# A change to a kernel

A Trainium2 kernel in raw Bass. Each change is traced through the code before it is run; then its result is given, and at the end why.

## The inputs

From the reference program:

~~~python
D_MODEL = 2048
BATCH = 1
SEQ = 512
DEPTH = 1
DN_HEADS = 8
DN_HEAD_DIM = 128
DN_WIDTH = DN_HEADS * DN_HEAD_DIM
CONV_WIDTH = 4
CHUNK = 64
DA_HEADS = 4
DA_HEAD_DIM = 128
DA_V_DIM = 2 * DA_HEAD_DIM
DA_QK_WIDTH = DA_HEADS * 2 * DA_HEAD_DIM
DA_WIDTH = DA_HEADS * DA_V_DIM
Q_BLOCK = 128
D_MIX = DN_WIDTH + DA_WIDTH
OFF_DN_QKV = 0
OFF_DN_Z = OFF_DN_QKV + 3 * DN_WIDTH
OFF_DN_B = OFF_DN_Z + DN_WIDTH
OFF_DN_A = OFF_DN_B + DN_HEADS
OFF_DA_Q = OFF_DN_A + DN_HEADS
OFF_DA_K = OFF_DA_Q + DA_QK_WIDTH
OFF_DA_V = OFF_DA_K + DA_QK_WIDTH
D_IN = OFF_DA_V + DA_WIDTH
D_FF = (((8 * D_MODEL + 2) // 3 + 255) // 256) * 256
EPS = 1e-6
kernel_name = "hymba_gdn_diffattn_alibi_swiglu"
_drawn_inputs = setup_inputs
def setup_inputs(seed: int = 0) -> dict:
    key = jax.random.key(seed)
    ks = jax.random.split(key, 20)
    f32 = jnp.float32
    L = DEPTH
    def nrm(k, shape, scale):
        return jax.random.normal(k, shape, f32) * scale
    dt = jnp.exp(jax.random.uniform(ks[5], (L, DN_HEADS), f32, math.log(1e-3), math.log(1e-1)))
    return {
        "x": nrm(ks[0], (BATCH, SEQ, D_MODEL), 1.0),
        "attn_norm_w": 1.0 + nrm(ks[1], (L, D_MODEL), 0.02),
        "w_in": nrm(ks[2], (L, D_MODEL, D_IN), D_MODEL ** -0.5),
        "conv_w": nrm(ks[3], (L, CONV_WIDTH, 3 * DN_WIDTH), CONV_WIDTH ** -0.5),
        "a_log": jnp.log(jax.random.uniform(ks[4], (L, DN_HEADS), f32, 1.0, 16.0)),
        "dt_bias": dt + jnp.log(-jnp.expm1(-dt)),
        "dn_norm_w": 1.0 + nrm(ks[6], (L, DN_HEAD_DIM), 0.02),
        "lam_q1": nrm(ks[7], (L, DA_HEAD_DIM), 0.1),
        "lam_k1": nrm(ks[8], (L, DA_HEAD_DIM), 0.1),
        "lam_q2": nrm(ks[9], (L, DA_HEAD_DIM), 0.1),
        "lam_k2": nrm(ks[10], (L, DA_HEAD_DIM), 0.1),
        "da_norm_w": 1.0 + nrm(ks[11], (L, DA_V_DIM), 0.02),
        "w_out": nrm(ks[12], (L, D_MIX, D_MODEL), D_MIX ** -0.5),
        "ffn_norm_w": 1.0 + nrm(ks[13], (L, D_MODEL), 0.02),
        "w_gate": nrm(ks[14], (L, D_MODEL, D_FF), D_MODEL ** -0.5),
        "w_up": nrm(ks[15], (L, D_MODEL, D_FF), D_MODEL ** -0.5),
        "w_down": nrm(ks[16], (L, D_FF, D_MODEL), D_FF ** -0.5),
        "final_norm_w": 1.0 + nrm(ks[17], (D_MODEL,), 0.02),
    }
def setup_inputs(seed=0):
    import zlib
    import numpy as np
    out = dict(_drawn_inputs(seed))
    spreads = {}
    factors = {'dn_norm_w': 7.511,
     'lam_k1': 3.54,
     'lam_q2': 3.453,
     'da_norm_w': 5.502,
     'ffn_norm_w': 4.393,
     'final_norm_w': 2.827}
    for name, (base, spread) in spreads.items():
        noise = np.random.default_rng([zlib.crc32(name.encode()), seed]).standard_normal(out[name].shape)
        drawn = base * np.exp(spread * noise) if base else spread * noise
        out[name] = __import__('jax').numpy.asarray(drawn.astype(out[name].dtype))
    for name, factor in factors.items():
        out[name] = (out[name] * factor).astype(out[name].dtype)
    return out
~~~

## The kernel

This version passes the check below. Parts that the changes do not touch are left out, as marked.

~~~python
import math
from contextlib import ExitStack
import concourse.bass as bass
from concourse import mybir
F32 = mybir.dt.float32
F32R = mybir.dt.float32r
ACT = mybir.ActivationFunctionType
ALU = mybir.AluOpType
AX = mybir.AxisListType
P = 128
T = 512
D = 2048
TB = T // P
KT = D // P
DN_HEADS, DA_HEADS = 8, 4
TAPS = 4
D_FF = 5632
# ... lines 18 to 23 left out
EPS = 1e-6
# ... lines 25 to 28 left out
SLOTS = 4
LEAD = 3
CHUNKS = 4
FF_GROUPS = D_FF // (4 * P)
U_HEADS = 1
U_ATT = U_HEADS + 4 * DN_HEADS
U_OUT = U_ATT + 6 * DA_HEADS
# ... lines 36 to 45 left out
DN_DVE = (["k", "q", "columns", "gaps", "gap_end", "decay_mask", "decay_beta", "m", "a",
# ... lines 47 to 53 stand in the diff
AT_ACT = (["v0", "v1"] + [f"exp{i}" for i in range(8)] + [f"p{k}" for k in range(TB)]
          + ["square0", "square1", "log", "rstd"])
AT_DVE = (["bias"] + [s for i in range(8) for s in (f"score{i}", f"max{i}")] + ["rsum", "rsum_lam"]
          + [s for q in range(TB) for s in (f"p_low{q}", f"p{q}")] + ["o0", "o1"])
PT_OFF = [sum(TB - i for i in range(k)) * P for k in range(TB)]
# ... lines 59 to 66 left out
def build(nc, x, attn_norm_w, w_in, conv_w, a_log, dt_bias, dn_norm_w, lam_q1, lam_k1, lam_q2, lam_k2,
          da_norm_w, w_out, ffn_norm_w, w_gate, w_up, w_down, final_norm_w, out):
    stack = ExitStack()
    def sb(name, shape, dt=F32, where=stack):
        return where.enter_context(nc.sbuf_tensor(name, shape, dt))
    def sem(name):
        return stack.enter_context(nc.semaphore(name))
    with stack:
        bank = [stack.enter_context(nc.psum_tensor(f"bank{i}", [P, 512], F32)) for i in range(8)]
# ... lines 76 to 78 left out
        h_high = sb("h_high", [P, KT, T], F32R)
        h_low = sb("h_low", [P, KT, T], F32R)
        x1 = sb("x1", [P, TB, D])
        mix = x1[:].rearrange("p t (k n) -> p (t k) n", n=T)
        ident = sb("ident", [P, P])
        ones = sb("ones", [P, P])
        part_sq = sb("part_sq", [P, TB, 4])
        ones_r = sb("ones_r", [P, P], F32R)
        small = sb("small", [P, 64])
        conv_rows = sb("conv_rows", [P, P])
        conv_t = sb("conv_t", [P, TAPS, 3, DN_HEADS])
# ... lines 90 to 96 left out
        sum_sq = small[:, 0:4]
        rstd_log = small[:, 4:8]
        rstd = small[:, 8:12]
# ... lines 100 to 124 left out
        level_m, mxs = sq, rs[:, 1, :]
        k_tiles = lambda view, a: view[:, a:a + 2, :]
        qk_sq = k_tiles(mix, 8)
        q_dec, k_dec, bv, m_t = (mix[:, k, :] for k in range(10, 14))
# ... lines 129 to 133 left out
        xi, yi = d("xi", [P, T]), d("yi", [P, T])
# ... lines 135 to 155 left out
        w_row = sb("w_row", [P, D], where=norms)
# ... lines 157 to 162 stand in the diff
        norms.enter_context(ffn)
        hid_high = sb("hid_high", [P, 4, T], F32R, where=ffn)
# ... lines 165 to 170 stand in the diff
        w_high_ready = sem("w_high_ready")
        w_low_ready = sem("w_low_ready")
        chunks_done = sem("chunks_done")
        x_landed = [sem(f"x_landed{t}") for t in range(TB)]
        row_landed = sem("row_landed")
        params_landed = sem("params_landed")
        const_step = sem("const_step")
        dve_const = sem("dve_const")
        norm_sq = sem("norm_sq")
        norm_log = sem("norm_log")
        norm_rstd = sem("norm_rstd")
        norm_sum = sem("norm_sum")
        norm_scaled = sem("norm_scaled")
        norm_diag = sem("norm_diag")
        out_scaled_act = sem("out_scaled_act")
        out_scaled = sem("out_scaled")
        norm_turned = sem("norm_turned")
        norm_high = sem("norm_high")
        norm_low = sem("norm_low")
# ... lines 190 to 193 left out
        param_turned = sem("param_turned")
        conv_ready = sem("conv_ready")
# ... lines 196 to 211 left out
        dn_pe, dn_act, dn_dve, dn_pool = sem("dn_pe"), sem("dn_act"), sem("dn_dve"), sem("dn_pool")
        at_pe, at_act, at_dve = sem("at_pe"), sem("at_act"), sem("at_dve")
        mix_high = sem("mix_high")
        mix_low = sem("mix_low")
        out_added = sem("out_added")
# ... lines 217 to 220 left out
        stored = sem("stored")
# ... lines 222 to 225 left out
            return {"q": 0, "k": DN_WIDTH, "v": 2 * DN_WIDTH, "z": OFF_Z}[kind] + head * P
# ... lines 227 to 232 stand in the diff
            base, i, per = span
            return scale * (base + j) + plus + i * (per * scale)
        def last_halves(span, j):
            return isinstance(span[1], int) and count(span, j + LEAD) >= HALVES
        def half_done(eng, span, j):
            eng.wait_ge(chunks_done, count(span, j + 1, CHUNKS))
        def chunk_done(eng, span, j, c):
            eng.wait_ge(chunks_done, count(span, j, CHUNKS, c + 1))
        S_HEADS = lambda h: (2 * U_HEADS, h, 8)
# ... lines 242 to 247 stand in the diff
        PARAMS = 16 * 10
        by_chunk = lambda t: t.rearrange("p (c i) -> p c i", c=TB)
        @block.sync
        def _(sp):
# ... lines 252 to 259 stand in the diff
                return view[:, :, bass.ds(col, P)]
            def load_head(h):
                for j, kind in enumerate("qkvz"):
# ... lines 263 to 272 left out
                load(u + 1, 1 - U_FF % 2, columns(up_v, n * (4 * P) + fb * P))
# ... lines 274 to 279 stand in the diff
                load_head(h)
            with sp.Fori(0, DA_HEADS) as n:
# ... lines 282 to 287 left out
            with sp.Fori(1, FF_GROUPS) as n:
# ... lines 289 to 291 left out
                for fb in range(1, 4):
# ... lines 293 to 303 stand in the diff
            def const(ins):
# ... lines 305 to 331 left out
            def squares(h):
# ... lines 333 to 337 left out
                pool.tensor_tensor(qk_low[:], qk_sq, qk_high[:].bitcast(F32), ALU.subtract).then_inc(qk_low_ready, 1)
            def head_levels(h):
                pool.wait_ge(dn_dve, after(DN_DVE, h, "m"))
                pool.tensor_tensor(by_chunk(level_m[:, 0, :]), by_chunk(m_t), mask(0), ALU.mult).then_inc(dn_pool, 1)
# ... lines 342 to 348 stand in the diff
                        pool.wait_ge(dn_pool, after(DN_POOL, h, "y0"))
                    pool.tensor_tensor(by_chunk(level_m[:, l % 2, :]), by_chunk(m_t), mask(l), ALU.mult
# ... lines 351 to 355 left out
            head_levels(DN_HEADS - 1)
# ... lines 357 to 375 stand in the diff
                act.dma_start(da_w[:, e:e + 1], da_norm_w[0, e * P:(e + 1) * P].rearrange("(c a) -> c a", a=1)
                              ).then_inc(params_landed, 16)
            for i, v in enumerate((lam_q1, lam_k1, lam_q2, lam_k2)):
                act.dma_start(lam_v[:, i, :], v[0:1, :].to_broadcast([P, P])).then_inc(params_landed, 16)
# ... lines 380 to 414 stand in the diff
            act.wait_ge(lam_step, 4)
            A(lam_exp, lam_dot, ACT.Exp).then_inc(lam_act, 1)
            act.wait_ge(params_landed, PARAMS)
            A(rate, alog_col, ACT.Exp).then_inc(lam_act, 1)
# ... lines 419 to 453 left out
            def dn(gap, h):
# ... lines 455 to 460 left out
                if gap == 2:
                    dve("gaps")
                    A(decay[:], decay[:], ACT.Exp).then_inc(dn_act, 1)
                    dve("gap_end")
                    A(q_dec, bank[4][:], ACT.Exp).then_inc(dn_act, 1)
                    A(ends[:, 1, :], ends[:, 0, :], ACT.Exp).then_inc(dn_act, 1)
# ... lines 467 to 473 stand in the diff
                        A(v_new[:, c % 2, :], bank[6][:, c * P:(c + 1) * P], ACT.Copy).then_inc(dn_act, 1)
                if gap == 29:
                    pe("o3")
                    A(sq[:, 0, :], bank[3][:], ACT.Square).then_inc(dn_act, 1)
# ... lines 478 to 512 left out
            def att(gap, n):
                def pe(name):
                    act.wait_ge(at_pe, after(AT_PE, n, name))
                if gap == 0:
                    for e in range(2):
                        pe(f"v_turn{e}")
                        A(v_tok[:, :, e * P:(e + 1) * P], bank[2 + e][:].rearrange("p (b c) -> p b c", b=TB), ACT.Copy
                          ).then_inc(at_act, 1)
                for i, (m, qb) in enumerate(SC):
                    if gap == 2 + 2 * i:
                        act.wait_ge(at_dve, after(AT_DVE, n, f"max{i}"))
                        e = ex[:, m, ex_block(qb)]
                        A(e, e, ACT.Exp, bias=neg_max[:, i:i + 1], accum_out=row_sum[:, i:i + 1]).then_inc(at_act, 1)
                for k in range(TB):
                    if gap == 22 + 2 * k:
                        pe(f"p_turn{k}")
                        w = (TB - k) * P
                        A(p_t[:, PT_OFF[k]:PT_OFF[k] + w], bank[2 + k % 2][:, 0:w], ACT.Copy).then_inc(at_act, 1)
                if gap == 31:
                    for e in range(2):
                        pe(f"pv{e}")
                        A(att_sq[:, e, :], bank[4 + e][:], ACT.Square).then_inc(at_act, 1)
                if gap == 33:
                    pe("squares")
                    A(att_rs[:, 0, :], bank[2][:], ACT.Ln, scale=1.0 / (2 * P), bias=EPS).then_inc(at_act, 1)
                    act.wait_ge(at_act, after(AT_ACT, n, "log"))
                    A(att_rs[:, 1, :], att_rs[:, 0, :], ACT.Exp, scale=-0.5).then_inc(at_act, 1)
            def head_window(h, before):
                span = S_HEADS(h)
                for gap in range(8 * CHUNKS):
                    if gap % CHUNKS == 0:
                        high(span, gap // CHUNKS)
# ... lines 545 to 551 stand in the diff
                        if gap == 3:
                            z_out(before)
# ... lines 554 to 591 left out
            with act.Fori(1, DA_HEADS) as n:
                att_window(n, n - 1)
# ... lines 594 to 606 stand in the diff
                    for e in range(2):
                        act.wait_ge(at_dve, after(AT_DVE, DA_HEADS - 1, f"o{e}"))
# ... lines 609 to 621 stand in the diff
                    act.wait_ge(hid_ready, 4 * n + fb - 1)
                A(gate_act[:, fb % 2, :], bank[2 + 2 * (fb % 2)][:], ACT.Silu).then_inc(gate_ready, 1)
            def hidden_high(n, fb):
                act.wait_ge(hid_ready, 4 * n + fb + 1)
                A(hid_high[:, fb, :], hidden[:, fb % 2, :], ACT.Copy).then_inc(hid_high_ready, 1)
# ... lines 627 to 648 left out
                        hidden_high(n, (j - 12) // 4)
# ... lines 650 to 664 stand in the diff
            def low(span, j):
                if last_halves(span, j):
                    return
                s = span[0] + j + LEAD
                dve.wait_ge(w_high_ready, count(span, j + LEAD + 1))
                V.tensor_tensor(w_low[:, s % SLOTS, :], raw[:, (s // 2) % 2, (s % 2) * HALF:(s % 2 + 1) * HALF],
                                w_high[:, s % SLOTS, :].bitcast(F32), ALU.subtract).then_inc(w_low_ready, 1)
# ... lines 672 to 677 left out
            def times_row(r, t, cols_of):
                V.tensor_tensor(xn[:, t, cols_of], x1[:, t, cols_of], w_row[:, cols_of], ALU.mult).then_inc(norm_scaled, 1)
            def diagonals(r, pair):
# ... lines 681 to 689 stand in the diff
                    for g in range(4):
                        dve.wait_ge(norm_high, 16 * r + 4 * t + g + 1)
                        at = (slice(None), slice(4 * g, 4 * g + 4), slice(t * P, (t + 1) * P))
# ... lines 693 to 705 left out
            for i in range(2):
                V.tensor_tensor(lam_v[:, 2 * i, :], lam_v[:, 2 * i, :], lam_v[:, 2 * i + 1, :], ALU.mult).then_inc(lam_step, 1)
                dve.wait_ge(lam_step, 2 * i + 1)
                V.tensor_reduce(lam_dot[:, i:i + 1], lam_v[:, 2 * i, :], AX.X, ALU.add).then_inc(lam_step, 1)
            dve.wait_ge(lam_act, 1)
# ... lines 711 to 718 stand in the diff
                if isinstance(h, int):
                    dve.wait_ge(conv_ready, 1)
# ... lines 721 to 777 left out
            def dn(gap, h):
# ... lines 779 to 827 left out
                for l in range(1, 7):
                    if gap == 6 + 2 * l:
                        if l < 6:
                            pe(f"xmx{l}")
                            V.tensor_tensor(xi[:], xi[:], bank[4][:], ALU.subtract).then_inc(dn_dve, 1)
                        if l < 5:
                            own(f"x{l}")
# ... lines 835 to 841 stand in the diff
                        pe(f"ks{c}")
                        V.scalar_tensor_tensor(out=resid[:], in0=bank[2][:, at], scalar=nbg_col[:, c:c + 1], in1=bv[:, at],
                                               op0=ALU.mult, op1=ALU.add).then_inc(dn_dve, 1)
# ... lines 845 to 858 left out
            def att(gap, n):
# ... lines 860 to 891 left out
                if gap == 33:
                    act("rstd")
                    for e in range(2):
                        if isinstance(n, int):
                            to = att_o[:, e, :]
                        else:
                            to = mix[:, bass.ds(2 * n + DN_HEADS + e, 1), :].rearrange("p a n -> p (a n)")
                        V.scalar_tensor_tensor(out=to, in0=bank[4 + e][:], scalar=da_w[:, e:e + 1],
                                               in1=att_rs[:, 1, :], op0=ALU.mult, op1=ALU.mult).then_inc(at_dve, 1)
# ... lines 901 to 914 stand in the diff
                    if gap % CHUNKS == 1:
                        low(span, gap // CHUNKS)
# ... lines 917 to 923 left out
            def att_window(n, before):
                span = S_ATT(n)
                for gap in range(12 * CHUNKS):
# ... lines 927 to 931 left out
                    if gap % CHUNKS == 1:
                        low(span, gap // CHUNKS)
# ... lines 934 to 952 stand in the diff
                    for e in range(2):
                        dve.wait_ge(mix_high, 8 + e)
                        V.tensor_tensor(h_low[:, KT - 2 + e, :], att_o[:, e, :], h_high[:, KT - 2 + e, :].bitcast(F32),
# ... lines 956 to 974 stand in the diff
                V.tensor_tensor(hidden[:, fb % 2, :], gate_act[:, fb % 2, :], bank[3 + 2 * (fb % 2)][:], ALU.mult
# ... lines 976 to 1002 left out
            half_done(dve, S_END, -1)
            product(FF_GROUPS - 1, 3)
# ... lines 1005 to 1031 stand in the diff
            def turn(out_ap, in_ap, n=P):
                return nc.tensor.transpose(out_ap, in_ap, ident[0:n, 0:n])
            def three(out_ap, stat, mov, start, stop):
                M(out_ap, stat[0], mov[0], start=start, stop=False, skip_group_check=True)
                M(out_ap, stat[0], mov[1], start=False, stop=False, skip_group_check=True)
                return M(out_ap, stat[1], mov[0], start=False, stop=stop, skip_group_check=True)
# ... lines 1038 to 1041 left out
            def column_chunk(span, j, c, b, part):
# ... lines 1043 to 1045 left out
                for kk in (2 * c, 2 * c + 1):
                    k = 8 * part + kk
# ... lines 1048 to 1069 stand in the diff
                            at = slice((4 * g + k) * P, (4 * g + k + 1) * P)
# ... lines 1071 to 1079 stand in the diff
                    column_chunk((0, 0, 4), j, c, 0, j)
            def gates_turned():
                pe.wait_ge(ba_dve, 6)
                for i, rows in enumerate((gates, betas)):
                    for c in range(TB):
                        last = turn(bank[2][:, (4 * i + c) * 16:(4 * i + c + 1) * 16], rows[:, c * P:(c + 1) * P], 16)
# ... lines 1086 to 1094 left out
            def dn(gap, h):
# ... lines 1096 to 1099 left out
                def pool(name):
                    pe.wait_ge(dn_pool, after(DN_POOL, h, name))
                def chunks(b, stat, mov):
                    for c in range(TB):
# ... lines 1104 to 1109 stand in the diff
                    last.then_inc(dn_pe, 1)
                if gap == 0:
                    pe.wait_ge(rows_picked, 2 * h + 1)
                    M(bank[4][:], ones_r[0:48, :], picked[:, 0, :], start=True, stop=True).then_inc(dn_pe, 1)
# ... lines 1114 to 1124 left out
                if gap == 4:
                    dve("gap_end")
                    act("decay_start")
# ... lines 1128 to 1139 stand in the diff
                            dve("k_dec")
                        else:
# ... lines 1142 to 1149 stand in the diff
                        dve(f"s{c - 1}")
                        M(bank[2][:, at], kT[:, at], state[:], start=True, stop=True).then_inc(dn_pe, 1)
# ... lines 1152 to 1222 left out
            def head_window(h, before):
                span = S_HEADS(h)
                for gap in range(8 * CHUNKS):
                    j, c = divmod(gap, CHUNKS)
                    if gap % 8 == 0:
# ... lines 1228 to 1233 stand in the diff
                        dn(gap, before)
# ... lines 1235 to 1261 left out
            h_parts = (h_high, h_low)
            pe.wait_ge(att_pre_ready, 6 * DA_HEADS)
            for gap in range(16 * CHUNKS):
                j, t = divmod(gap, CHUNKS)
                if j < 4 and t == 0:
# ... lines 1267 to 1282 stand in the diff
                    pe.wait_ge(hid_ready, 4 * n + fb - 1)
# ... lines 1284 to 1292 stand in the diff
                        row_chunk(span, j0 + j, t, (hid_high, hid_low), 2 * (j % 2), j % 2 == 0, j % 2 == 1)
            for fb in range(4):
                pair(S_FF0, 4 * fb, 0, fb)
            with pe.Fori(1, FF_GROUPS) as n:
                pair(S_FF(n), 0, n, 0)
# ... lines 1298 to 1304 stand in the diff
def kernel(**inputs):
# ... lines 1306 to 1319 left out
~~~

## The check

Each version is built for the chip and then run in the instruction-level simulator with its race detector on. The run must end, and the outputs must be finite and agree with the reference within bounds. A version can fail by a data race, a semaphore race, a deadlock, NaN or inf, wrong values, a read of memory that it has not written, or a refusal by the build. The simulator fills memory that was never written with NaN and refuses most reads of bytes that still belong to an earlier tile. The race detector takes semaphore waits and drains, with what follows from them, as order. Queue order serves between TensorE's matmuls and transposes, except in the row-tile case below; on another engine it does not order a compute instruction's write after an earlier compute instruction's read, whatever the distance. It also counts as data races, when nothing orders them, two engines on one PSUM bank and 32-partition quadrant, reads included; two matmuls from different row tiles of one tiling mode into one bank and quadrant; and two Pool instructions in which different Q7 cores both read or both write the same 16 partitions, the cores being counted from each operand's start partition. A wait on an engine's compute instruction covers its earlier compute instructions. Most reads of SBUF or PSUM bytes last written under another tensor's name are refused, padding included.

## Change 1, to the kernel above

~~~diff
--- before.py
+++ after.py
@@ -47,7 +47,7 @@
            "bv", "k_dec", "chunk_decay", "q_dec", "x0"]
           + [s for l in range(1, 6) for s in (f"x{l}", f"y{l}")] + ["y6"]
           + ["s0"] + [s for c in (1, 2) for s in (f"r{c}", f"s{c}")] + ["r3", "o_scaled", "o"])
-DN_POOL = ["level0", "y0"] + [f"level{l}" for l in range(1, 7)]
+DN_POOL = ["level0", "y0"] + [f"level{l}" for l in range(1, 6)]
 SC = [(m, qb) for m in range(2) for qb in range(TB)]
 AT_PE = (["v_turn0", "v_turn1"] + [f"score{i}" for i in range(8)] + [f"p_turn{k}" for k in range(TB)]
          + ["pv0", "pv1", "squares"])
@@ -157,6 +157,7 @@
         turning = ExitStack()
         norms.enter_context(turning)
         xn = sb("xn", [P, TB, D], where=turning)
+        squares_out = sb("squares_out", [P, T], where=turning)
         diag = sb("diag", [P, TB, P], where=turning)
         turning.close()
         ffn = ExitStack()
@@ -165,6 +166,7 @@
         hid_low = sb("hid_low", [P, 4, T], F32R, where=ffn)
         gate_act = sb("gate_act", [P, 2, T], where=ffn)
         hidden = sb("hidden", [P, 2, T], where=ffn)
+        last_squares = sb("last_squares", [P, T], where=ffn)
         ffn.close()
         norms.close()
         raw_landed = [sem("raw_landed0"), sem("raw_landed1")]
@@ -227,6 +229,10 @@
         def att_column(u, head):
             return (OFF_V, OFF_V + P, OFF_Q, OFF_K, OFF_Q + P, OFF_K + P)[u] + head * 2 * P
         OUT_BANKS = (0, 1, 6, 7)
+        MIX_SPLITS = ((0, 2), (4, 6), (8, 10, 12))
+        PAIR = (slice(0, 2), slice(2, 4))
+        ADDED_END = 32 + 16 * (FF_GROUPS - 1)
+        END_BANKS = (OUT_BANKS[0:2], OUT_BANKS[2:4])
         NORM_BANKS = ((2, 3, 4, 5), OUT_BANKS)
         block = stack.enter_context(nc.Block())
         def count(span, j, scale=1, plus=0):
@@ -242,6 +248,7 @@
         S_ATT = lambda n: (2 * U_ATT, n, 12)
         S_OUT0 = (2 * U_OUT, 0, 4)
         S_OUT1 = lambda g: (2 * U_OUT + 16, g, 4)
+        S_OUT1_LAST = (2 * U_OUT + 28, 0, 4)
         S_FF0 = (2 * U_FF, 0, 24)
         S_FF = lambda n: (2 * U_FF + 16 - 24, n, 24)
         S_END = (HALVES - 8, 0, 8)
@@ -252,8 +259,6 @@
             def load(u, slot, src, blocks=KT):
                 if not isinstance(u, int) or u >= 2:
                     sp.wait_ge(w_low_ready, 2 * u - 2)
-                else:
-                    sp.wait_ge(x_landed[2 + u], 16)
                 sp.dma_start(raw[:, slot, :].rearrange("p (k n) -> p k n", k=blocks), src
                              ).then_inc(raw_landed[slot], 16)
             def columns(view, col):
@@ -274,6 +279,10 @@
             def load_down(u, n):
                 for c in range(4):
                     load(u + c, (U_FF + c) % 2, down_v[:, bass.ds(n * 4, 4), c * T:(c + 1) * T], 4)
+            for t in range(TB):
+                sp.dma_start(x1[:, t, :], x[0, t * P:(t + 1) * P, :]).then_inc(x_landed[t], 16)
+                if t == 1:
+                    sp.dma_start(w_row[:], attn_norm_w[0:1, :].to_broadcast([P, D])).then_inc(row_landed, 16)
             load(0, 0, columns(in_v, OFF_B))
             load_head(0)
             with sp.Fori(1, DN_HEADS) as h:
@@ -293,11 +302,11 @@
                     load_pair(u + 4 + 2 * fb, n, fb)
             load_down(UNITS - 4, FF_GROUPS - 1)
             for t in range(TB):
-                if t < 2:
-                    sp.wait_ge(out_scaled_act, t + 1)
-                sp.wait_ge(out_scaled, (1, 2, 4, 6)[t])
-                sp.dma_start(out[0, t * P:(t + 1) * P, :], x1[:, t, :]).then_inc(stored, 16)
-            sp.wait_ge(stored, 16 * TB)
+                for i, scaled in enumerate((out_scaled_act, out_scaled)):
+                    sp.wait_ge(scaled, t + 1)
+                    at = slice(i * (D // 2), (i + 1) * (D // 2))
+                    sp.dma_start(out[0, t * P:(t + 1) * P, at], x1[:, t, at]).then_inc(stored, 16)
+            sp.wait_ge(stored, 2 * 16 * TB)
         @block.gpsimd
         def _(pool):
             steps = [0]
@@ -342,7 +351,7 @@
                 pool.wait_ge(dn_pool, after(DN_POOL, h, "level0"))
                 pool.tensor_tensor(by_chunk(yi[:]), ident[:].rearrange("p (c i) -> p c i", c=1).to_broadcast([P, TB, P]),
                                    by_chunk(level_m[:, 0, :]), ALU.subtract).then_inc(dn_pool, 1)
-                for l in range(1, 7):
+                for l in range(1, 6):
                     if l >= 3:
                         pool.wait_ge(dn_pe, after(DN_PE, h, f"mx{l - 2}"))
                     if l == 2:
@@ -357,19 +366,44 @@
         @block.scalar
         def _(act):
             A = nc.scalar.activation
-            def high(span, j):
+            def high(span, j, by_block=False):
                 if last_halves(span, j):
                     return
                 s = span[0] + j + LEAD
                 act.wait_ge(raw_landed[(s // 2) % 2], 16 * (s // 4 + 1) + span[1] * (span[2] * 4))
-                if not isinstance(span[1], int) or s >= SLOTS:
+                if by_block:
+                    act.wait_ge(chunks_done, CHUNKS * span[0] + CHUNKS * 3 + (j + LEAD - SLOTS) + 1)
+                elif not isinstance(span[1], int) or s >= SLOTS:
                     half_done(act, span, j + LEAD - SLOTS)
                 A(w_high[:, s % SLOTS, :], raw[:, (s // 2) % 2, (s % 2) * HALF:(s % 2 + 1) * HALF], ACT.Copy
                   ).then_inc(w_high_ready, 1)
-            for t in range(TB):
-                act.dma_start(x1[:, t, :], x[0, t * P:(t + 1) * P, :]).then_inc(x_landed[t], 16)
-                if t == 0:
-                    act.dma_start(w_row[:], attn_norm_w[0:1, :].to_broadcast([P, D])).then_inc(row_landed, 16)
+            def rstds(r, i, two):
+                if r == 0:
+                    act.wait_ge(norm_sq, 2 * i + 2)
+                else:
+                    act.wait_ge(norm_sum, 2 * (r - 1) + i + 1)
+                if r > 0:
+                    act.wait_ge(norm_diag, 4 * r)
+                A(rstd_log[:, two], sum_sq[:, two], ACT.Ln, scale=1.0 / D, bias=EPS).then_inc(norm_log, 1)
+                act.wait_ge(norm_log, 2 * r + i + 1)
+                A(rstd[:, two], rstd_log[:, two], ACT.Exp, scale=-0.5).then_inc(norm_rstd, 1)
+            def high_parts(r):
+                for t in range(TB):
+                    for g in range(4):
+                        act.wait_ge(norm_turned, 16 * r + 4 * t + g + 1)
+                        A(h_high[:, 4 * g:4 * g + 4, t * P:(t + 1) * P],
+                          bank[NORM_BANKS[t % 2][g]][:].rearrange("p (k i) -> p k i", k=4), ACT.Copy).then_inc(norm_high, 1)
+            def group_square(to, t, g, added, squared):
+                act.wait_ge(out_added, added)
+                act.wait_ge(norm_sq, squared)
+                A(to[:], x1[:, t, bass.ds(g * T, T)], ACT.Square, accum_out=part_sq[:, t, bass.ds(g, 1)]
+                  ).then_inc(norm_sq, 1)
+            for pair in range(2):
+                for t in (2 * pair, 2 * pair + 1):
+                    act.wait_ge(x_landed[t], 16)
+                    A(h_low[:, 4 * t:4 * t + 4, :].rearrange("p k n -> p (k n)"), x1[:, t, :], ACT.Square,
+                      accum_out=sum_sq[:, t:t + 1]).then_inc(norm_sq, 1)
+                rstds(0, pair, PAIR[pair])
             act.dma_start(conv_rows[0:TAPS * 24, :], conv_w[0].rearrange("t (b c) -> (t b) c", c=P)).then_inc(params_landed, 16)
             act.dma_start(dn_w[:], dn_norm_w[0].rearrange("(c a) -> c a", a=1)).then_inc(params_landed, 16)
             for e in range(2):
@@ -380,35 +414,6 @@
             act.wait_ge(dve_const, 2)
             act.dma_start(dt_col[8:16, :], dt_bias[0].rearrange("(c a) -> c a", a=1)).then_inc(params_landed, 16)
             act.dma_start(alog_col[8:16, :], a_log[0].rearrange("(c a) -> c a", a=1)).then_inc(params_landed, 16)
-            def rstds(r, pair):
-                two = slice(2 * pair, 2 * pair + 2)
-                if r == 0:
-                    act.wait_ge(norm_sq, 2 * pair + 2)
-                else:
-                    act.wait_ge(norm_sum, 2 * r - 1 + pair)
-                if r > 0:
-                    act.wait_ge(norm_diag, 4 * r)
-                A(rstd_log[:, two], sum_sq[:, two], ACT.Ln, scale=1.0 / D, bias=EPS).then_inc(norm_log, 1)
-                act.wait_ge(norm_log, 2 * r + pair + 1)
-                A(rstd[:, two], rstd_log[:, two], ACT.Exp, scale=-0.5).then_inc(norm_rstd, 1)
-            def high_parts(r):
-                for t in range(TB):
-                    for g in range(4):
-                        act.wait_ge(norm_turned, 16 * r + 4 * t + g + 1)
-                        A(h_high[:, 4 * g:4 * g + 4, t * P:(t + 1) * P],
-                          bank[NORM_BANKS[t % 2][g]][:].rearrange("p (k i) -> p k i", k=4), ACT.Copy).then_inc(norm_high, 1)
-            def group_square(r, t, g, added):
-                act.wait_ge(out_added, added + t + 1)
-                if not isinstance(g, int) or r > 1 or g > 0:
-                    act.wait_ge(norm_sq, TB + 16 * (r - 1) + 4 * g + t - 3)
-                A(bank[2 + t][:], x1[:, t, bass.ds(g * T, T)], ACT.Square, accum_out=part_sq[:, t, bass.ds(g, 1)]
-                  ).then_inc(norm_sq, 1)
-            for pair in range(2):
-                for t in (2 * pair, 2 * pair + 1):
-                    act.wait_ge(x_landed[t], 16)
-                    A(h_low[:, 4 * t:4 * t + 4, :].rearrange("p k n -> p (k n)"), x1[:, t, :], ACT.Square,
-                      accum_out=sum_sq[:, t:t + 1]).then_inc(norm_sq, 1)
-                rstds(0, pair)
             high_parts(0)
             for j in range(-LEAD, 0):
                 high((0, 0, 4), j)
@@ -467,7 +472,10 @@
                 for l in range(1, 7):
                     if gap == 5 + 2 * l:
                         pe(f"mx{l}")
-                        A(mxs, bank[3][:], ACT.Copy).then_inc(dn_act, 1)
+                        if l < 6:
+                            A(mxs, bank[3][:], ACT.Copy).then_inc(dn_act, 1)
+                        else:
+                            A(mxs[64:P, 0:T // 2], bank[3][0:64, 0:T // 2], ACT.Copy).then_inc(dn_act, 1)
                 for c in range(TB):
                     if gap == 19 + 3 * c:
                         pe(f"vn{c}")
@@ -545,7 +553,7 @@
                     if before is None:
                         if gap == 0:
                             gates_beta()
-                        if gap == 4:
+                        if gap == 13:
                             gate_columns()
                     else:
                         dn(gap, before)
@@ -594,13 +602,15 @@
             half_done(act, S_OUT0, -1)
             att_out(DA_HEADS - 1, 5)
             act.wait_ge(at_dve, all_done(AT_DVE, DA_HEADS - 1))
-            for k in range(0, KT - 2, 2):
-                A(h_high[:, k:k + 2, :], mix[:, k:k + 2, :], ACT.Copy).then_inc(mix_high, 1)
+            for j, pairs in enumerate(MIX_SPLITS):
+                for k in pairs:
+                    A(h_high[:, k:k + 2, :], mix[:, k:k + 2, :], ACT.Copy).then_inc(mix_high, 1)
+                high(S_OUT0, j)
             act.wait_ge(mix_low, 7)
             for t in range(TB):
                 act.dma_start(x1[:, t, :], x[0, t * P:(t + 1) * P, :]).then_inc(x_landed[t], 16)
             for gap in range(16 * CHUNKS):
-                if gap % CHUNKS == 0:
+                if gap % CHUNKS == 0 and gap // CHUNKS >= len(MIX_SPLITS):
                     high(S_OUT0, gap // CHUNKS)
                 att(gap, DA_HEADS - 1)
                 if gap == 35:
@@ -609,13 +619,20 @@
                         A(h_high[:, KT - 2 + e, :], att_o[:, e, :], ACT.Copy).then_inc(mix_high, 1)
             act.wait_ge(at_dve, all_done(AT_DVE, DA_HEADS))
             act.dma_start(w_row[:], ffn_norm_w[0:1, :].to_broadcast([P, D])).then_inc(row_landed, 16)
-            with act.Fori(0, 4) as g:
+            with act.Fori(0, 3) as g:
                 for j in range(4):
                     high(S_OUT1(g), j)
                 for t in range(TB):
-                    group_square(1, t, g, 4 * g + 16)
-            for pair in range(2):
-                rstds(1, pair)
+                    group_square(squares_out, t, g, 4 * g + 16 + t + 1, TB + 4 * g + t)
+            high(S_OUT1_LAST, 0)
+            for t in range(TB):
+                if t == 3:
+                    for j in (1, 2):
+                        high(S_OUT1_LAST, j, by_block=True)
+                group_square(squares_out, t, 3, 28 + t + 1, TB + 12 + t)
+                if t % 2 == 1:
+                    rstds(1, t // 2, PAIR[t // 2])
+            high(S_OUT1_LAST, 3, by_block=True)
             high_parts(1)
             def gate_out(n, fb):
                 if not isinstance(n, int) or 4 * n + fb >= 2:
@@ -650,15 +667,17 @@
             hidden_high(FF_GROUPS - 1, 3)
             for j in range(8):
                 high(S_END, j)
-                if j % 2 == 1:
+                if j in (1, 3):
                     for t in range(TB):
-                        group_square(2, t, j // 2, 32 + 16 * (FF_GROUPS - 1) + 4 * (j // 2))
-            for pair in range(2):
-                rstds(2, pair)
-            for t in range(2):
-                act.wait_ge(norm_rstd, 5)
-                act.wait_ge(norm_scaled, TB + 16 + 12)
-                A(x1[:, t, 0:D - T], x1[:, t, 0:D - T], ACT.Copy, scale=rstd[:, t:t + 1]).then_inc(out_scaled_act, 1)
+                        group_square(last_squares, t, j // 2, ADDED_END + 4 * (j // 2) + t + 1,
+                                     TB + 16 + 4 * (j // 2) + t)
+            for t in range(TB):
+                for c in (2, 3):
+                    group_square(last_squares, t, c, ADDED_END + 8 + 2 * t + c - 1, TB + 16 + 8 + 2 * t + c - 2)
+                rstds(2, t, slice(t, t + 1))
+                act.wait_ge(norm_rstd, 4 + t + 1)
+                act.wait_ge(norm_scaled, TB + 16 + 8)
+                A(x1[:, t, 0:D // 2], x1[:, t, 0:D // 2], ACT.Copy, scale=rstd[:, t:t + 1]).then_inc(out_scaled_act, 1)
         @block.vector
         def _(dve):
             V = nc.vector
@@ -681,9 +700,8 @@
                 dve.wait_ge(norm_rstd, 2 * r + pair + 1)
                 for t in (2 * pair, 2 * pair + 1):
                     V.tensor_scalar(diag[:, t, :], ident[:], rstd[:, t:t + 1], None, ALU.mult).then_inc(norm_diag, 1)
-            def sums(r, pair, n):
+            def sums(two, n):
                 dve.wait_ge(norm_sq, n)
-                two = slice(2 * pair, 2 * pair + 2)
                 V.tensor_reduce(sum_sq[:, two], part_sq[:, two, :], AX.X, ALU.add).then_inc(norm_sum, 1)
             def low_parts(r):
                 for t in range(TB):
@@ -711,8 +729,6 @@
             V.scalar_tensor_tensor(out=lam, in0=lam_exp[:, 0:1], scalar=LAM_INIT, in1=lam_exp[:, 1:2],
                                    op0=ALU.add, op1=ALU.subtract).then_inc(lam_step, 1)
             V.tensor_scalar(da_w[:], da_w[:], 1.0 - LAM_INIT, None, ALU.mult).then_inc(lam_step, 1)
-            dve.wait_ge(param_turned, 1)
-            V.tensor_copy(conv_t[:].rearrange("p t j h -> p (t j h)"), bank[7][:, 0:TAPS * 24]).then_inc(conv_ready, 1)
             low((0, 0, 4), 0)
             low((0, 0, 4), 1)
             def pick_taps(h):
@@ -835,7 +851,12 @@
                             V.transpose(yi[:], xi[:]).then_inc(dn_dve, 1)
                         else:
                             pe(f"xmx_turn{l}")
-                            V.tensor_tensor(yi[:], yi[:], bank[5][:], ALU.subtract).then_inc(dn_dve, 1)
+                            if l == 5:
+                                to, turned = yi[:], bank[5][:]
+                            else:
+                                to = by_chunk(yi[0:64, :])[:, :, 64:P]
+                                turned = by_chunk(bank[5][0:64, 0:T // 2])
+                            V.tensor_tensor(to, to, turned, ALU.subtract).then_inc(dn_dve, 1)
                 for c in range(TB):
                     at = slice(c * P, (c + 1) * P)
                     if gap == 18 + 3 * c and c > 0:
@@ -901,14 +922,18 @@
             def head_window(h, before):
                 span = S_HEADS(h)
                 for gap in range(8 * CHUNKS):
-                    if gap == 0:
+                    if gap == 6 and before is None:
+                        dve.wait_ge(param_turned, 1)
+                        V.tensor_copy(conv_t[:].rearrange("p t j h -> p (t j h)"), bank[7][:, 0:TAPS * 24]
+                                      ).then_inc(conv_ready, 1)
+                    if gap == 6:
                         pick_taps(h)
                     if gap == 24:
                         pick_rows(h, before)
                     if before is None:
                         if gap == 0:
                             gates_beta()
-                        if gap == 4:
+                        if gap == 13:
                             gate_columns()
                     else:
                         dn(gap, before)
@@ -934,19 +959,21 @@
             att_window(0, None)
             with dve.Fori(1, DA_HEADS) as n:
                 att_window(n, n - 1)
-            for k in range(0, KT - 2, 2):
-                dve.wait_ge(mix_high, k // 2 + 1)
-                V.tensor_tensor(h_low[:, k:k + 2, :], mix[:, k:k + 2, :], h_high[:, k:k + 2, :].bitcast(F32),
-                                ALU.subtract).then_inc(mix_low, 1)
-            def add_block(span, j, t, cols_of, x_loaded=False):
+            for j, pairs in enumerate(MIX_SPLITS):
+                for k in pairs:
+                    dve.wait_ge(mix_high, k // 2 + 1)
+                    V.tensor_tensor(h_low[:, k:k + 2, :], mix[:, k:k + 2, :], h_high[:, k:k + 2, :].bitcast(F32),
+                                    ALU.subtract).then_inc(mix_low, 1)
+                low(S_OUT0, j)
+            def add_block(span, j, t, cols_of, x_loaded=False, c=None, b=None):
                 if x_loaded:
                     dve.wait_ge(x_landed[t], 32)
-                chunk_done(dve, span, j, t)
+                chunk_done(dve, span, j, t if c is None else c)
                 at = x1[:, t, cols_of]
-                V.tensor_tensor(at, at, bank[OUT_BANKS[t]][:], ALU.add).then_inc(out_added, 1)
+                V.tensor_tensor(at, at, bank[OUT_BANKS[t] if b is None else b][:], ALU.add).then_inc(out_added, 1)
             for gap in range(16 * CHUNKS):
                 j = gap // CHUNKS
-                if gap % CHUNKS == 0:
+                if gap % CHUNKS == 0 and j >= len(MIX_SPLITS):
                     low(S_OUT0, j)
                 att(gap, DA_HEADS - 1)
                 if gap == 35:
@@ -956,19 +983,28 @@
                                         ALU.subtract).then_inc(mix_low, 1)
                 if j % 4 == 3:
                     add_block(S_OUT0, j, gap % CHUNKS, slice(j // 4 * T, (j // 4 + 1) * T), x_loaded=True)
-            with dve.Fori(0, 4) as g:
+            def out_times_row(g, t):
+                dve.wait_ge(row_landed, 32)
+                dve.wait_ge(out_added, 4 * g + 16 + t + 1)
+                times_row(1, t, bass.ds(g * T, T))
+            with dve.Fori(0, 3) as g:
                 for j in range(4):
                     low(S_OUT1(g), j)
                 for t in range(TB):
                     add_block(S_OUT1(g), 3, t, bass.ds(g * T, T))
                 for t in range(TB):
-                    dve.wait_ge(row_landed, 32)
-                    dve.wait_ge(out_added, 4 * g + 16 + t + 1)
-                    times_row(1, t, bass.ds(g * T, T))
-            for pair in range(2):
-                sums(1, pair, 4 + 12 + 2 * pair + 2)
-            for pair in range(2):
-                diagonals(1, pair)
+                    out_times_row(g, t)
+            low(S_OUT1_LAST, 0)
+            for t in range(TB):
+                if t == 3:
+                    for j in (1, 2):
+                        low(S_OUT1_LAST, j)
+                add_block(S_OUT1_LAST, t, t, slice(D - T, D), c=3)
+                out_times_row(3, t)
+                if t % 2 == 1:
+                    sums(PAIR[t // 2], TB + 12 + t + 1)
+                    diagonals(1, t // 2)
+            low(S_OUT1_LAST, 3)
             low_parts(1)
             def product(n, fb):
                 dve.wait_ge(gate_ready, 4 * n + fb + 1)
@@ -1005,27 +1041,28 @@
             hidden_low(FF_GROUPS - 1, 3)
             for j in range(8):
                 low(S_END, j)
-                if j % 2 == 1:
+                if j in (1, 3):
                     for t in range(TB):
                         add_block(S_END, j, t, slice(j // 2 * T, (j // 2 + 1) * T))
-                    if j == 1:
-                        dve.wait_ge(row_landed, 48)
-                if j % 2 == 0 and j > 0:
+                if j in (2, 4):
+                    dve.wait_ge(row_landed, 48)
                     c = j // 2 - 1
                     for t in range(TB):
                         dve.wait_ge(norm_sq, TB + 16 + 4 * c + t + 1)
                         at = slice(c * T, (c + 1) * T)
                         V.tensor_tensor(x1[:, t, at], x1[:, t, at], w_row[:, at], ALU.mult).then_inc(norm_scaled, 1)
-            for pair in range(2):
-                sums(2, pair, TB + 16 + 12 + 2 * pair + 2)
-            for t in range(TB):
-                dve.wait_ge(norm_rstd, 2 * 2 + t // 2 + 1)
-                at = slice(D - T, D)
+            def scale_block(t):
+                dve.wait_ge(norm_rstd, 4 + t + 1)
+                at = slice(D // 2, D)
                 V.scalar_tensor_tensor(out=x1[:, t, at], in0=x1[:, t, at], scalar=rstd[:, t:t + 1], in1=w_row[:, at],
                                        op0=ALU.mult, op1=ALU.mult).then_inc(out_scaled, 1)
-                if t >= 2:
-                    V.tensor_scalar(x1[:, t, 0:D - T], x1[:, t, 0:D - T], rstd[:, t:t + 1], None, ALU.mult
-                                    ).then_inc(out_scaled, 1)
+            for t in range(TB):
+                add_block(S_END, 4 + t, t, slice(2 * T, 3 * T), c=1, b=END_BANKS[t % 2][0])
+                if t > 0:
+                    scale_block(t - 1)
+                add_block(S_END, 4 + t, t, slice(3 * T, D), c=3, b=END_BANKS[t % 2][1])
+                sums(slice(t, t + 1), TB + 16 + 8 + 2 * t + 2)
+            scale_block(TB - 1)
         @block.tensor
         def _(pe):
             M = nc.tensor.matmul
@@ -1048,22 +1085,24 @@
                     last = three(bank[b][:], weights(slot, slice(kk * P, (kk + 1) * P)), (h_high[:, k, :], h_low[:, k, :]),
                                  k == 0, k == KT - 1)
                 last.then_inc(chunks_done, 1)
-            def row_chunk(span, j, t, acts, k0, start, stop):
+            def row_chunk(span, j, t, acts, k0, start, stop, b=None):
                 slot = (span[0] + j) % SLOTS
                 if t == 0:
                     half_ready(span, j)
                 for kk in range(2):
-                    last = three(bank[OUT_BANKS[t]][:], tuple(a[:, k0 + kk, t * P:(t + 1) * P] for a in acts),
+                    last = three(bank[OUT_BANKS[t] if b is None else b][:], tuple(a[:, k0 + kk, t * P:(t + 1) * P] for a in acts),
                                  weights(slot, slice(kk * T, (kk + 1) * T)), start and kk == 0, stop and kk == 1)
                 last.then_inc(chunks_done, 1)
             pe.wait_ge(const_step, CONSTS)
             pe.wait_ge(dve_const, 3)
             def norm(r, scaled):
                 for t in range(TB):
-                    pe.wait_ge(norm_scaled, scaled if r else t + 1)
+                    pe.wait_ge(norm_scaled, scaled + t + 1)
                     pe.wait_ge(norm_diag, TB * r + t + 1)
                     for g in range(4):
                         b = NORM_BANKS[t % 2][g]
+                        if r == 1 and t == 1 and g == 0:
+                            pe.wait_ge(out_added, 32)
                         if t >= 2:
                             pe.wait_ge(norm_low, 16 * r + 4 * (t - 2) + g + 1)
                         for k in range(4):
@@ -1071,9 +1110,6 @@
                             last = M(bank[b][:, k * P:(k + 1) * P], xn[:, t, at], diag[:, t, :], start=True, stop=True)
                         last.then_inc(norm_turned, 1)
             norm(0, 0)
-            pe.wait_ge(params_landed, PARAMS)
-            pe.wait_ge(norm_low, 16)
-            turn(bank[7][:, 0:TAPS * 24], conv_rows[0:TAPS * 24, :], TAPS * 24).then_inc(param_turned, 1)
             pe.wait_ge(norm_low, 16)
             for j in range(2):
                 for c in range(CHUNKS):
@@ -1104,6 +1140,10 @@
                         at = slice(c * P, (c + 1) * P)
                         last = M(bank[b][:, at], stat[:, at], mov[:, at], start=True, stop=True)
                     last.then_inc(dn_pe, 1)
+                def halves(b, stat, mov):
+                    for c in range(TB):
+                        last = M(bank[b][0:64, c * 64:(c + 1) * 64], stat(c), mov(c), start=True, stop=True)
+                    last.then_inc(dn_pe, 1)
                 def turns(b, src):
                     for c in range(TB):
                         last = turn(bank[b][:, c * P:(c + 1) * P], src[:, c * P:(c + 1) * P])
@@ -1128,12 +1168,16 @@
                     turns(4, kT[:])
                 for l in range(1, 7):
                     if gap == 5 + 2 * l:
-                        pool(f"level{l}")
+                        if l < 6:
+                            pool(f"level{l}")
                         if l == 1:
                             dve("x0")
                         else:
                             dve(f"x{l - 1}")
-                        chunks(3, level_m[:, l % 2, :], xi[:])
+                        if l < 6:
+                            chunks(3, level_m[:, l % 2, :], xi[:])
+                        else:
+                            halves(3, lambda c: m_t[:, c * P + 64:(c + 1) * P], lambda c: xi[:, c * P:c * P + 64])
                     if gap == 6 + 2 * l:
                         act(f"mx{l}")
                         if l == 1:
@@ -1142,8 +1186,10 @@
                             dve(f"y{l - 1}")
                         if l < 6:
                             chunks(4, yi[:], mxs)
-                        if l > 4:
+                        if l == 5:
                             chunks(5, mxs, yi[:])
+                        if l == 6:
+                            halves(5, lambda c: mxs[:, c * 64:(c + 1) * 64], lambda c: yi[:, c * P + 64:(c + 1) * P])
                 for c in range(TB):
                     at = slice(c * P, (c + 1) * P)
                     if gap == 18 + 3 * c and c > 0:
@@ -1228,6 +1274,9 @@
                         head_unit_ready(h, gap // 8)
                     column_chunk(span, j, c, (U_HEADS + j // 2) % 2, j % 2)
                     if before is None:
+                        if gap == 2:
+                            pe.wait_ge(params_landed, PARAMS)
+                            turn(bank[7][:, 0:TAPS * 24], conv_rows[0:TAPS * 24, :], TAPS * 24).then_inc(param_turned, 1)
                         if gap == 12:
                             gates_turned()
                     else:
@@ -1267,16 +1316,23 @@
                     pe.wait_ge(mix_low, j + 1)
                 if j % 4 == 0 and j > 0:
                     pe.wait_ge(out_added, j - 4 + t + 1)
+                if gap == 0:
+                    att(gap, DA_HEADS - 1)
                 row_chunk(S_OUT0, j, t, h_parts, 2 * (j % 4), j % 4 == 0, j % 4 == 3)
-                att(gap, DA_HEADS - 1)
+                if gap > 0:
+                    att(gap, DA_HEADS - 1)
             pe.wait_ge(mix_low, 9)
-            with pe.Fori(0, 4) as g:
+            with pe.Fori(0, 3) as g:
                 for j in range(4):
                     for t in range(TB):
                         if j == 0:
                             pe.wait_ge(out_added, 4 * g + 12 + t + 1)
                         row_chunk(S_OUT1(g), j, t, h_parts, 8 + 2 * j, j == 0, j == 3)
-            norm(1, TB + 16)
+            for t in range(TB):
+                pe.wait_ge(out_added, 24 + t + 1)
+                for j in range(4):
+                    row_chunk(S_OUT1_LAST, j, t, h_parts, 8 + 2 * j, j == 0, j == 3)
+            norm(1, TB + 12)
             pe.wait_ge(norm_low, 32)
             def pair(span, j0, n, fb):
                 if not isinstance(n, int) or 4 * n + fb >= 2:
@@ -1284,9 +1340,9 @@
                 for j in range(4):
                     for c in range(CHUNKS):
                         column_chunk(span, j0 + j, c, 2 + 2 * (fb % 2) + j // 2, j % 2)
-            def down(span, j0, n, added):
+            def down(span, j0, n, added, halves=8):
                 pe.wait_ge(hid_low_ready, 4 * n + 4)
-                for j in range(8):
+                for j in range(halves):
                     for t in range(TB):
                         if j % 2 == 0:
                             pe.wait_ge(out_added, added + 4 * (j // 2) - 4 + t + 1)
@@ -1298,7 +1354,12 @@
                 down(S_FF(n), 4, n - 1, 16 * n + 16)
                 for fb in range(1, 4):
                     pair(S_FF(n), 8 + 4 * fb, n, fb)
-            down(S_END, 0, FF_GROUPS - 1, 32 + 16 * (FF_GROUPS - 1))
+            down(S_END, 0, FF_GROUPS - 1, ADDED_END, halves=4)
+            for t in range(TB):
+                pe.wait_ge(out_added, ADDED_END + (4 + 2, 8, 8 + 2, 8 + 4)[t])
+                for j in range(4, 8):
+                    row_chunk(S_END, j, t, (hid_high, hid_low), 2 * (j % 2), j % 2 == 0, j % 2 == 1,
+                              b=END_BANKS[t % 2][j // 2 - 2])
     return nc
 _INS = ["x", "attn_norm_w", "w_in", "conv_w", "a_log", "dt_bias", "dn_norm_w", "lam_q1", "lam_k1", "lam_q2", "lam_k2",
         "da_norm_w", "w_out", "ffn_norm_w", "w_gate", "w_up", "w_down", "final_norm_w"]
~~~

### Trace

1. Hunks in order.
 - `DN_POOL` loses `level6`; the Pool loop ends at 5.
 - `squares_out` and `last_squares` are new, 2 KiB per partition each, in the `turning` and `ffn` scopes.
 - `MIX_SPLITS`, `PAIR`, `ADDED_END`, `END_BANKS` and `S_OUT1_LAST` are new.
 - SP now issues the first x and `w_row` loads; the `x_landed` wait in `load` goes. Stores are split into two column halves.
 - ACT: `high(by_block)`, `rstds(r, i, two)`, squares into SBUF, a half-size `mx6`, `high(S_OUT0, j)` hoisted into the mix split loop, a new end order.
 - DVE: half-size y6, the `conv_t` copy moved to gap 6, `low(S_OUT0, j)` hoisted, the last out group and the last down group done by token block.
 - PE: `halves` for level 6, the parameter turn at gap 2, `att(0)` before the first row chunk, token-outer last groups.

2. Level 6. Does `halves(3, ...)` give what mask 6 gave? It multiplies `m_t[:, c*P+64:(c+1)*P]` by `xi[:, c*P:c*P+64]`. After level 5 the inverse is block diagonal by 64, so `xi[64:128, 0:64]` is zero and only the off-diagonal block of `m_t` counts. The 64x64 result for each chunk goes to `bank[3][0:64, c*64...]`, and ACT moves it to `mxs[64:P, 0:T // 2]`. The second product reads all 128 rows of `mxs`; rows 0 to 63 hold finite mx5 values, met by `yi[0:64, 64:128]`, still zero. The DVE destination `by_chunk(yi[0:64, :])[:, :, 64:P]` is [64, 4, 64], matching `bank[5][0:64, 0:T // 2]`. Values hold.

3. Level 6 order. ACT waits mx6, and a wait covers earlier PE work, so PE's level-5 reads of `mxs` are done. `m_t` for the next head follows y6, which waits xmx_turn6. No printed line still names `level6`. Closed.

4. First loads. The x loads and `w_row` are issued from SP, and each has its semaphore: ACT waits `x_landed[t]` at 16, and the later ACT reload brings it to 32. Dropping the wait in `load` affects only `raw`, which the x loads do not touch. Closed.

5. SBUF squares. `squares_out` is written only by ACT; `group_square` waits `norm_sq` at 4, 5, ... up to 19, so each write follows the previous one. Earlier tenants of the bytes are DeltaNet and attention buffers, finished before `out_added` 17, which ACT waits. `last_squares` waits 20 to 27, then 28 to 35. Closed. The growth is 2 KiB per scope and the total cannot be formed.

6. The rstd counts. r=1: `norm_sum` 1 and 2, `norm_log` 3 and 4, `norm_rstd` 3 and 4. r=2: `norm_sum` 3 to 6, `norm_rstd` 5 to 8, awaited as `4 + t + 1`. Reuse of `rstd` waits `norm_diag` 4, then 8. Consistent.

7. Last out group. With base B, half j of token t is chunk 4B+4t+j+1. `high(1, by_block=True)` waits 4B+12+1, exactly t=3, j=0, the last reader of that slot; j=2 and j=3 wait 14 and 15. DVE adds wait 4B+4t+4. PE waits `out_added` 25 to 28 before reusing the banks. At t=1, `sums` waits `norm_sq` 18, which ACT reaches before `rstds(1, 0)`. `norm(1, TB + 12)` waits 17 to 20, and bank 0 at t=1 waits `out_added` 32. No cycle there.

8. The end. PE waits ADDED_END plus 6, 8, 10, 12; adds arrive as 4 (j=1), 4 (j=3), then two per token. Banks 0 and 1 are free after add 6, banks 6 and 7 after 8, 0 and 1 again after 10. Squares wait plus 9, 10, 11, ... matching. `norm_scaled` reaches 28 before ACT's scale. Closed.

9. Hoisted weights in S_OUT0. ACT now runs `for j, pairs in enumerate(MIX_SPLITS)` with `high(S_OUT0, j)` inside, all before its gap loop. With base B=2*U_OUT=114, `high(S_OUT0, 2)` has s=119 and calls `half_done(act, span, 1)`, which waits chunks_done 4*(114+2)=464: every row chunk of j=0 and j=1, PE gaps 0 to 7. Can PE reach the gap 7 chunk while ACT and DVE have run no `att(gap, DA_HEADS - 1)`?

10. DVE side: `low(S_OUT0, 2)` waits `w_high_ready` of `count(span, 6)`, the increment of that same `high`. DVE's `att` loop for the last head is after it. So until PE finishes chunk 7, neither v0, v1 from ACT nor score0, max0 from DVE is issued for this head.

11. PE side: gap 0 runs `att(0)` and then the chunk; gaps 1 to 7 run the chunk and then `att`. The gap 7 chunk is therefore behind PE's `att(0)` to `att(6)`. `att` on PE is left out, but its frame is printed. The row chunks hold banks 0, 1, 6, 7 (`OUT_BANKS`) from j=0 to j=3. v_turn0 and v_turn1 go to `bank[2 + e]`, released by ACT's copies at its gap 0. Only banks 4 and 5 are free for scores. ACT takes exp i at gap `2 + 2 * i`, so max2 is needed by gap 6; printed PE steps stand at the same gap as their consumers or earlier (mx at `5 + 2 * l` on both), which puts score2 at PE gap 6 or before.

12. Could score2 go without a wait? Scores 0 and 1 can take banks 4 and 5. A third needs bank 4 or 5 again, behind DVE's score0 or score1, or bank 2 or 3, behind ACT's v0 or v1. Packing score2 beside score0 would still need an ordering against DVE's read, since two engines on one bank and quadrant is a collision by the Trainium skill's PSUM page. Either way PE waits on an item of step 10.

13. The cycle: PE in `att` at gap 6 or earlier waits for DVE score0 (or ACT v0); DVE waits in `low(S_OUT0, 2)` for `w_high_ready`; ACT waits in `high(S_OUT0, 2)` for chunk 464; that chunk is behind PE's `att`. `high(S_OUT0, 1)` needs only gaps 0 to 3 and can pass on banks 4 and 5. In the old code high(2) came at ACT gap 8, with ACT `att(0)` to `att(7)` already issued, and DVE likewise. Putting `att(0)` first on PE does not help: it issues v_turn, while the release is on ACT behind the stall.

14. Weighing: steps 2 to 8 close. The cycle of step 13 has no timing in it, since all three queues are in order, so it is met on every schedule. Its one unprinted link is the exact gap and bank of score2; the printed bank use leaves little room. Forecast: a deadlock at the start of the output projection.

Verdict before the run: it deadlocks (chance of passing: 20 in 100).

### Result

The version failed with a data race.

~~~text
RaceCondition: Single-core race (core 0)
WRITE(small) without proper synchronization with prior op WRITE(small) which is DVE instruction #2, but this WRITE is only synchronized with DVE instructions through #0.
Prior Instruction I-1792 : DVE Memset out=[dt.float32@small_set:[[64, 128], [1, 64]]] mode=Const constant=0  update:S[dve_const]++1
Current Instruction I-597 : ACT Activation wait:S[x_landed0]>=16 out=[dt.float32r@h_low_set:[[8192, 128], [1, 2048]], dt.float32@small_set:[[64, 128], [1, 1]]] in=[dt.float32@x1_set:[[8192, 128], [1, 2048]], 0, 1, 0] func=ActivationFunctionType.Square  update:S[norm_sq]++1
~~~

## Trying a fix

The prior write is the DVE Memset of all of `small`, [64, 128] by 64 columns, DVE instruction #2, which raises `dve_const`. The current write is ACT's first Square: its accumulator output goes to `sum_sq[:, 0:1]`, a column of `small`. ACT waits only `x_landed[0]` at 16, a DMA's count, so it is ordered with DVE through #0 only. Before the change the squares came after `act.wait_ge(dve_const, 2)`; the change moved their loop ahead of it and left the wait behind. Step 4 followed the loads alone. A repair can order all writes of `sum_sq`, `rstd_log` and `rstd` after the memset. One wait before the loop does that and keeps the squares early. Count 2 is likely enough, since it served those writes before.

~~~diff
--- before.py
+++ after.py
@@ -399,4 +399,5 @@
                 A(to[:], x1[:, t, bass.ds(g * T, T)], ACT.Square, accum_out=part_sq[:, t, bass.ds(g, 1)]
                   ).then_inc(norm_sq, 1)
+            act.wait_ge(dve_const, 2)
             for pair in range(2):
                 for t in (2 * pair, 2 * pair + 1):
~~~

The wait restores the edge that the old order gave, ahead of all four squares and both `rstds`, and the loads stay on SP. It adds no cycle as long as the first two DVE constants need nothing from ACT; the old wait rested on the same. The later wait on `dve_const` becomes redundant and harmless. The main risk is a fault that this early stop hid, above all the deadlock of step 13, which rests on left-out lines. Chance of passing: 62 in 100.

The patched version deadlocked.

~~~text
DeadlockException: Deadlock detected!
simulate(): machine quiescent with 42 timeline(s) still parked — deadlock:
  core 0 I-1191: parked on SemWait { wait: SyncWait { sync_type: semaphore, id: 104, ant_name: Some("chunks_done"), wait_mode: sem_ge_imm, wait_value: Some(460), wait_reg: None }, receive_overhead_ns: 8 }
  core 0 I-1192: parked on DeviceAcquire { device: Engine { engine: Activation, component: WAIT_STAGE }, role: OTHER, parts: DeviceParts { mask: 65535, mode: 0 } }
  core 0 I-1193: parked on DeviceAcquire { device: Engine { engine: Activation, component: WAIT_STAGE }, role: OTHER, parts: DeviceParts { mask: 65535, mode: 0 } }
  core 0 I-1194: parked on DeviceAcquire { device: Engine { engine: Activation, component: WAIT_STAGE }, role: OTHER, parts: DeviceParts { mask: 65535, mode: 0 } }
[cut]
~~~

### A second try, on top of the first

The first fault is gone; a deadlock that it hid now shows. The message, cut after ACT's queue, parks ACT on `chunks_done` 460. With base 2 * 57 = 114, `high(S_OUT0, 1)` calls `half_done(act, span, 0)`, which waits 4 * 115 = 460: the row chunks of gaps 0 to 3. So the cycle of steps 9 to 13 is real, one call earlier than step 13 has it. Chunk 3 stands behind PE's `att(0)` to `att(2)`, which likely wait for `v0`, `v1` or a DVE item of the last head. ACT issues its own only after the hoisted calls, and DVE's `low(S_OUT0, 1)` waits for that same `high`. The repair must return `high` and `low` 1 and 2 to their gaps. Only j = 0, whose wait of 456 ACT has already passed, may stay hoisted.

~~~diff
--- before.py
+++ after.py
@@ -607,10 +607,11 @@
                 for k in pairs:
                     A(h_high[:, k:k + 2, :], mix[:, k:k + 2, :], ACT.Copy).then_inc(mix_high, 1)
-                high(S_OUT0, j)
+                if j == 0:
+                    high(S_OUT0, j)
             act.wait_ge(mix_low, 7)
             for t in range(TB):
                 act.dma_start(x1[:, t, :], x[0, t * P:(t + 1) * P, :]).then_inc(x_landed[t], 16)
             for gap in range(16 * CHUNKS):
-                if gap % CHUNKS == 0 and gap // CHUNKS >= len(MIX_SPLITS):
+                if gap % CHUNKS == 0 and gap > 0:
                     high(S_OUT0, gap // CHUNKS)
                 att(gap, DA_HEADS - 1)
@@ -966,5 +967,6 @@
                     V.tensor_tensor(h_low[:, k:k + 2, :], mix[:, k:k + 2, :], h_high[:, k:k + 2, :].bitcast(F32),
                                     ALU.subtract).then_inc(mix_low, 1)
-                low(S_OUT0, j)
+                if j == 0:
+                    low(S_OUT0, j)
             def add_block(span, j, t, cols_of, x_loaded=False, c=None, b=None):
                 if x_loaded:
@@ -975,5 +977,5 @@
             for gap in range(16 * CHUNKS):
                 j = gap // CHUNKS
-                if gap % CHUNKS == 0 and j >= len(MIX_SPLITS):
+                if gap % CHUNKS == 0 and j > 0:
                     low(S_OUT0, j)
                 att(gap, DA_HEADS - 1)
~~~

ACT meets 460 at gap 4 and 464 at gap 8, with `att(0)` to `att(3)` and `att(0)` to `att(7)` issued first, as in the passing kernel; DVE follows the same gaps. Each `high` and `low` still runs once and in order, so no count moves. The early first split and PE's early `att(0)` remain. What is left is a fault in the later, still unreached parts: the token-ordered last groups, or an overlap under `squares_out` or `last_squares`. Chance of passing: 70 in 100.

The patched version passed the check.

The run bears out both patches together: the wait on `dve_const` orders the squares, and the version ends without a deadlock; it was not run on a chip. Both are cures. The old wait on `dve_const` rested on less than the first try says, since it stood behind ACT's parameter loads and the new one stands ahead of them. The second try's "must" is too strict: other places behind the `att` steps that the awaited chunks need would do, as long as they are also ahead of whatever waits for work that needs these halves. Given up is the hoist of `high` and `low` 1 and 2; the first weight split stays early. Which item of PE's `att` blocked was a guess at left-out lines.

## Why change 1 failed

Two rules decide. The first agrees with the Trainium skill's architecture page: engines run in parallel, and unsynchronized access to the same memory is a hazard. Before the change `act.wait_ge(dve_const, 2)`, ahead of the `dt_col` load, also covered the squares, only because they followed it on the same queue. `x_landed[0]` comes from SP's DMA and says nothing about DVE.

On a chip a late memset would zero a sum of squares and spoil `rstd`. The x DMA probably gives the memset time to finish first, but nothing guarantees it; not run.

The second rule is that a wait must not stand, on its own queue, ahead of work that the awaited instruction needs. Before the change `high(S_OUT0, 1)` and `high(S_OUT0, 2)` stood at gaps 4 and 8, behind ACT's `att` steps of the earlier gaps, and DVE's `low` likewise. That putting both calls and DVE's `low` back there ended the stall fits that the chunks awaited at 460 needed some of those steps.

The trace in hindsight. Step 1 listed the ACT helpers but not that the squares loop moved above the parameter loads. Step 4 then asked only about `raw` and `x_landed` and closed. The printed diff showed more: the new loop, with `accum_out=sum_sq[:, t:t + 1]`, stands above the context line `act.wait_ge(dve_const, 2)`, while the removed loop stood below it. `sum_sq = small[:, 0:4]` is printed. The memset itself is not, but a constants wait passed over by moved code was the cue to ask.

The deadlock that step 14 forecast did exist; the race only stopped the version first. The second run met it at `high(S_OUT0, 1)`, which step 13 lets pass on banks 4 and 5. So PE stopped at `att(2)` or earlier, and the tale of `score2` at gap 6 rested on left-out lines; which item it waited for is still not printed. Steps 9 and 10 and the shape of the cycle hold, and the patched version, with both calls back at their gaps, passed. Step 14's "steps 2 to 8 close" repeats the error of step 4.

To carry over. When a block moves earlier on an engine's queue, list every wait it used to follow, and for each buffer it reads or writes, accumulator outputs included, check that it is still ordered with every conflicting access, an initial memset included. List also every wait that the block brings with it, and check that what it awaits needs nothing that now stands behind it on the same queue.
